# A change to a kernel

A Trainium2 kernel in raw Bass. Each change is traced through the code before it is run; then its result is given, and at the end why.

## The inputs

From the reference program:

~~~python
D_MODEL = 1024
BATCH = 1
SEQ = 256
DEPTH = 2
DEC_BATCH = 8
DEC_SEQ = 4
PAST_LEN = 1024
PAGE_SIZE = 128
SGU_GROUPS = 4
SGU_GROUP_DIM = D_MODEL // 8
SGU_DIM = SGU_GROUPS * SGU_GROUP_DIM
CHUNK = 128
MOBA_HEADS = 8
MOBA_HEAD_DIM = D_MODEL // 16
MOBA_DIM = MOBA_HEADS * MOBA_HEAD_DIM
MOBA_BLOCK = 256
MOBA_TOPK = 3
MOBA_Q_CHUNK = 32
MEM_LEN = 256
MEM_HEADS = 4
MEM_HEAD_DIM = D_MODEL // 8
MEM_DIM = MEM_HEADS * MEM_HEAD_DIM
D_FF = ((8 * D_MODEL // 3 + 255) // 256) * 256
ROPE_THETA = 10000.0
NORM_EPS = 1e-6
MASK_VALUE = -1e30
IN_SPLITS = [SGU_DIM, 2 * SGU_DIM, 2 * SGU_DIM + MOBA_DIM, 2 * SGU_DIM + 2 * MOBA_DIM, 2 * SGU_DIM + 3 * MOBA_DIM, 2 * SGU_DIM + 3 * MOBA_DIM + MEM_DIM]
IN_COLS = IN_SPLITS[-1] + 3 * D_MODEL
kernel_name = "hybrid_gmlp_moba_memory_decoder_step"
~~~

The reference program's inputs, by name, type and shape:

~~~text
x_prompt: float32 [1, 256, 1024]
x_sample: float32 [8, 4, 1024]
mem_prompt: float32 [1, 256, 1024]
cache_k: float32 [2, 80, 128, 8, 64]
cache_v: float32 [2, 80, 128, 8, 64]
cache_mem_k: float32 [2, 8, 256, 4, 128]
cache_mem_v: float32 [2, 8, 256, 4, 128]
page_table: int32 [8, 8]
ffn1_norm: float32 [2, 1024]
ffn1_w1: float32 [2, 1024, 2816]
ffn1_w3: float32 [2, 1024, 2816]
ffn1_w2: float32 [2, 2816, 1024]
mix_norm: float32 [2, 1024]
w_in: float32 [2, 1024, 6144]
sgu_ln_g: float32 [2, 512]
sgu_ln_b: float32 [2, 512]
sgu_w: float32 [2, 4, 128, 128]
sgu_b: float32 [2, 4, 128]
mem_norm: float32 [2, 1024]
w_mem_kv: float32 [2, 1024, 1024]
w_a_out: float32 [2, 512, 1024]
w_b_out: float32 [2, 512, 1024]
w_c_out: float32 [2, 512, 1024]
w_o: float32 [2, 1024, 1024]
ffn2_norm: float32 [2, 1024]
ffn2_w1: float32 [2, 1024, 2816]
ffn2_w3: float32 [2, 1024, 2816]
ffn2_w2: float32 [2, 2816, 1024]
final_norm: float32 [1024]
~~~

## The kernel

This version passes the check below. Parts that the changes do not touch are left out, as marked.

~~~python
from contextlib import ExitStack
import numpy as np
import concourse.bass as bass
from concourse import mybir
F32 = mybir.dt.float32
F32R = mybir.dt.float32r
I32 = mybir.dt.int32
ALU = mybir.AluOpType
ACT = mybir.ActivationFunctionType
AX = mybir.AxisListType
P = 128
D = 1024
KD = D // P
SEQ, DEC_B, DEC_T = 256, 8, 4
NS = DEC_B * DEC_T
T = SEQ + NS
DEPTH = 2
FF = 2816
KF = FF // P
W = 256
SGU = 512
GATE0 = 3072
MEM = 256
PAST = 1024
PAGE = 128
HD = 64
# ... lines 27 to 30 left out
UP = FF // W
C_ID = 0
C_COS, C_SIN = 128, 128 + T
C_CAUSAL = C_SIN + T
# ... lines 35 to 42 stand in the diff
    c = np.zeros((P, C_ALL), np.float32)
    p = np.arange(P)
    c[:, C_ID:C_ID + P] = np.eye(P)
    pos = np.concatenate([np.arange(SEQ), np.tile(PAST + np.arange(DEC_T), DEC_B)]).astype(np.float32)
    half = HD // 2
    inv = np.float32(10000.0) ** (-np.arange(half, dtype=np.float32) * np.float32(2.0) / np.float32(HD))
    ang = pos[None, :] * inv.astype(np.float32)[p % half][:, None]
    c[:, C_COS:C_COS + T] = np.cos(ang.astype(np.float64))
    c[:, C_SIN:C_SIN + T] = np.sin(ang.astype(np.float64)) * np.where(p % HD < half, -1.0, 1.0)[:, None]
    key = np.arange(SEQ)
    c[:, C_CAUSAL:C_CAUSAL + P] = np.where(key[None, :P] <= p[:, None], 0.0, NEG)
    c[:, C_CAUSAL + P:C_CAUSAL + 384] = np.where(key[None, :] <= p[:, None] + P, 0.0, NEG)
    k = np.arange(NS)
    for g in range(2):
# ... lines 57 to 65 stand in the diff
LAYER_UNITS = 224
U_MEM, U_QK, U_SLOT, U_GA, U_BRB, U_WO, U_FFN2 = 68, 76, 84, 100, 140, 148, 156
DOWN_NK = [8, 8, 6]
SLOT_TILES = [8, 9, 2, 3, 0, 1, 10, 11]
def gate_steps():
# ... lines 71 to 73 left out
    return (pair("A", 0) + pair("A", 1) + [("a", 0, None)] + pair("A", 2) + [("a", 1, None)] + pair("A", 3) + [("a", 2, None)]
            + [("C", 0, 0)] + a3 + [("C", 0, 1)] + pair("C", 1) + [("c", 0, None)] + pair("C", 2) + [("c", 1, None)]
            + pair("C", 3) + [("c", 2, None)] + pair("B", 0) + pair("B", 1) + [("B", 2, 0)] + c3 + [("B", 2, 1)] + pair("B", 3))
STEPS = gate_steps()
# ... lines 78 to 100 left out
    for kind, g, h in STEPS:
# ... lines 102 to 150 left out
def turn_of(h):
    return h % 3 if h < 8 else h % 2
def bank_uses():
# ... lines 154 to 161 stand in the diff
            u += [("mpT", 3)] if n == 7 else []
            u += [("mo0", 3)] if n == 9 else []
            u += [("mo1", 3)] if n == 11 else []
# ... lines 165 to 184 left out
def tiled(w):
    depth, rows, cols = w.shape
    return np.ascontiguousarray(w.reshape(depth, rows // P, P, cols // W, W).transpose(0, 3, 2, 1, 4))
def build(nc, A):
# ... lines 189 to 197 left out
    def sb(name, shape, dt=F32):
        return at(name, shape, dt, room(int(np.prod(shape[1:])) * 4))
    def sem(name):
        return st.enter_context(nc.semaphore(name))
# ... lines 202 to 216 left out
    cst = sb("consts", [P, C_ALL])
# ... lines 218 to 220 left out
    u_t = sb("u_T", [P, 4, T])
    gv = sb("gv_T", [P, 4, T])
# ... lines 223 to 227 left out
    rows_a = sb("rows_a", [P, 3, 512])
    vrows_at = base[0]
    vrows = sb("v_rows", [P, 3, 512])
    mkT = sb("mk_T", [P, 4, MEM])
    mvrow = sb("mv_rows", [P, 2, 512])
    wmT = sb("sgu_wT", [P, 4, P])
    sgb = sb("sgu_bias", [P, 4, P])
    sil_at = base[0]
    sil = sb("sil", [P, 2, T])
    hf = sb("hf", [P, 2, T])
    scaled = sb("scaled", [P, 2, T])
# ... lines 239 to 245 stand in the diff
    ones = ones_t[:]
    eps_t = sb("eps", [P, 1])
    soft2 = sb("soft2", [P, 2, 256])
    soft_at = base[0]
    soft = [sb(f"soft{i}", [P, 2, 256]) for i in range(2)] + [soft2]
    ptp = [sb(f"probs_T{i}", [P, 4, P]) for i in range(2)]
    ptp.append(at("probs_T2", [P, 4, P], F32, u_at + 4608))
    tail_hi, tail_lo = hh_at + 8 * T * 4, hl_at + 8 * T * 4
    S = at("scores", [P, 2, 1056], F32, tail_lo)
# ... lines 255 to 280 left out
    res = st.enter_context(nc.psum_tensor("res", [P, 4, 512], F32))
# ... lines 282 to 284 left out
    raw_loaded = [sem(f"raw_loaded{u}") for u in range(NR)]
    first_raw, first_hi, first_lo = sem("first_unit_raw"), sem("first_unit_hi"), sem("first_unit_lo")
    hi_done, lo_done, w_used = sem("hi_done"), sem("lo_done"), sem("w_used")
    evac = [sem(f"evac{s}") for s in range(2)]
    x_ready, nh_ready, norm_ready = sem("x_ready"), sem("norm_hi_ready"), sem("norm_ready")
    sq_ready, sqs_ready = sem("squares_ready"), sem("square_sums_ready")
    nf_ready, mixh_ready, mixn_ready = sem("mix_norm_f32"), sem("mix_norm_hi"), sem("mix_norm_ready")
    memsum_ready = sem("memsum_ready")
    memsq_ready, memn_ready, mem_hi, mem_lo = sem("memsq_ready"), sem("memn_ready"), sem("mem_hi_ready"), sem("mem_lo_ready")
    sil_ready, hh_ready, h_ready = sem("sil_ready"), sem("h_hi_ready"), sem("h_ready")
    rope_q, rope_k, qbd_zero, qbd_ready = sem("rope_q"), sem("rope_k"), sem("qbd_zero"), sem("qbd_ready")
    ln_sum, xc_ready, lnsq_ready, vn_ready = sem("ln_sum"), sem("xc_ready"), sem("lnsq_ready"), sem("vn_ready")
# ... lines 297 to 303 stand in the diff
    s_max, s_exp, ms_max = sem("past_max"), sem("past_exp"), sem("mem_max")
    filled = [sem(f"bank_filled{b}") for b in range(4)]
    emptied = [sem(f"bank_emptied{b}") for b in range(4)]
    page_loaded = {b: sem(f"page_loaded_{b}") for b in HOME_NAMES}
    pool_loaded = {b: sem(f"pool_loaded_{b}") for b in HOME_NAMES}
    def loaded(q):
        return (pool_loaded if by_pool(q) else page_loaded)[HOMES[q]]
    quad_used = sem("quad_used")
    dve_step, act_step = sem("dve_step"), sem("act_step")
    ld_x = [sem(f"ld_x{g}") for g in range(4)]
    ld_const, ld_gain, ld_mem, ld_page, ld_sw, ld_sb = (sem(n) for n in (
        "ld_const", "ld_gain", "ld_mem", "ld_page_ids", "ld_sgu_w", "ld_sgu_b"))
    out_mk, out_mv, out_vn, out_k, out_v, out_y = (sem(n) for n in ("out_mk", "out_mv", "out_vn", "out_k", "out_v", "out_y"))
    banks, fills = number_banks()
    def bk(name):
        return gb[:, banks[name][0], :]
    def fill(name):
        return filled[banks[name][0]], fills[name]
# ... lines 322 to 325 left out
    def empty(name):
        return emptied[banks[name][0]], banks[name][1]
# ... lines 328 to 331 left out
    def filled_of(name):
        return filled[banks[name][0]]
    def emptied_of(name):
        return emptied[banks[name][0]]
# ... lines 336 to 340 left out
    def _(pe):
# ... lines 342 to 344 left out
        def claim(name):
            b, n = banks[name]
            claimed[b] += 1
            assert claimed[b] == n, name
            if n > 1:
                pe.wait_ge(emptied[b], n - 1)
        def drained(name):
            pe.wait_ge(*empty(name))
        def half(s, h, nk, moving, n=T, begin=None, end=None, ready=None):
# ... lines 354 to 363 left out
            for c, k in order:
# ... lines 365 to 370 left out
                for j, (w_, m_) in enumerate(((a, hi), (a, lo), (b, hi))):
                    mm = pe.matmul(res[:, 2 * s + c, 0:n], w_, m_, start=begin and k == 0 and j == 0,
                                   stop=end and k == kh - 1 and j == 2)
            mm.then_inc(w_used, 1)
# ... lines 375 to 378 left out
        def mem_rows(s):
# ... lines 380 to 382 left out
            for h in range(2):
                i = unit[0]
                pe.wait_ge(lo_done, i + 1)
                for t in range(2):
                    for k in range(4):
                        a, b = mem_h[:, 4 * h + k, t * P:(t + 1) * P], mem_l[:, 4 * h + k, t * P:(t + 1) * P]
                        w_h, w_l = whi[i % NH][:, k, :], wlo[i % NR][:, k, :]
                        for j, (m_, w_) in enumerate(((a, w_h), (b, w_h), (a, w_l))):
                            mm = pe.matmul(res[:, 2 * s + t, 0:W], m_, w_, start=h == 0 and k == 0 and j == 0,
                                           stop=h == 1 and k == 3 and j == 2)
                mm.then_inc(w_used, 1)
# ... lines 394 to 396 left out
        def sum_of(name, src, n, *ready):
            claim(name)
            pe.wait_ge(*ready)
            pe.matmul(bk(name)[:, 0:n], ones, src[:, 0, 0:n], start=True, stop=True).then_inc(filled_of(name), 1)
# ... lines 401 to 420 left out
        def transposes(name, src, dst_cols):
            claim(name)
            for d, i_ in zip(dst_cols, src):
                mm = pe.transpose(d, i_, ident[0:i_.shape[0], 0:i_.shape[0]])
            mm.then_inc(filled_of(name), 1)
# ... lines 426 to 428 left out
        def rows(name, src, t):
            c0, m = t * P, (P if t < 2 else NS)
            transposes(name, [src[:, c, c0:c0 + m] for c in range(4)], [bk(name)[0:m, c * P:(c + 1) * P] for c in range(4)])
        def key_quad(L, q, q_, name, col):
            b, use = quad_use(L, q)
            pe.wait_ge(loaded(q), 64 * use)
            for c in range(4):
                for e in range(4):
                    mm = pe.matmul(bk(name)[32 * e:32 * e + 32, col:col + P], q_[:, c, e, :],
                                   page[b][e][:, c * P:(c + 1) * P], start=c == 0, stop=c == 3)
            mm.then_inc(quad_used, 1)
        def value_quad(L, q, probs, name, begin, end):
            b, use = quad_use(L, q)
            pe.wait_ge(loaded(q), 64 * use)
            for e in range(4):
                mm = pe.matmul(bk(name)[32 * e:32 * e + 32, :], probs[:, 32 * e:32 * e + 32], page[b][e][:],
                               start=begin, stop=end)
            mm.then_inc(quad_used, 1)
        def mix(L):
# ... lines 448 to 475 left out
            pe.wait_ge(evac[0], RES * L + RES_FFN + RES_MEM + 3)
            pe.wait_ge(evac[1], RES * L + RES_FFN + RES_MEM + 3)
            rows(f"vr0.{L}", work, 0)
# ... lines 479 to 488 stand in the diff
                keys(i)
            pe.wait_ge(rope_k, L + 1)
            pe.wait_ge(qbd_ready, 3 * L + 2)
            claim(f"newS.{L}")
            for G in range(2):
                for c in range(4):
                    mm = pe.matmul(bk(f"newS.{L}")[:, G * NS:(G + 1) * NS], qbd[G][:, c, :, :], qk[:, 4 + c, SEQ:T],
                                   start=c == 0, stop=c == 3)
            mm.then_inc(filled_of(f"newS.{L}"), 1)
# ... lines 498 to 504 left out
            sum_of(f"ln2.{L}", lnsq, T, ln_sum, 2 * L + 2)
# ... lines 506 to 508 left out
            probs_T(L, 0, "b", 1)
            w_in_half(21)
            probs_T(L, 0, "n", 2)
            pe.wait_ge(vn_ready, L + 1)
# ... lines 513 to 519 stand in the diff
            def spatial(g):
# ... lines 521 to 532 stand in the diff
        def probs_T(L, G, part, i):
            if part == "n":
                transposes(f"pTn{G}.{L}", [S[:, G, PAST:PAST + NS]], [bk(f"pTn{G}.{L}")[0:NS, 0:P]])
            else:
# ... lines 537 to 541 left out
        def gates(L, spatial):
            def pair_scores(n):
                claim(f"S{n}.{L}")
                claim(f"S{n + 1}.{L}")
                for qt in range(2):
                    for i in range(2):
                        f = slice(HD * i, HD * i + HD)
                        mm = pe.matmul(bk(f"S{n + i}.{L}")[:, qt * P:(1 + 2 * qt) * P], qk[f, n // 2, qt * P:(qt + 1) * P],
                                       qk[f, 4 + n // 2, 0:(1 + qt) * P], start=True, stop=True)
                        if qt:
                            mm.then_inc(filled_of(f"S{n + i}.{L}"), 1)
            def mem_scores(n):
                nm = f"S{n}.{L}"
                claim(nm)
                for qt in range(2):
                    mm = pe.matmul(bk(nm)[:, qt * 256:(qt + 1) * 256], cq[:, n - 8, qt * P:(qt + 1) * P], mkT[:, n - 8, :],
                                   start=True, stop=True)
                mm.then_inc(filled_of(nm), 1)
# ... lines 560 to 566 left out
            def pair_out(n):
                nm = f"O{n}.{L}"
                drained(f"PT{n + 1}.{L}")
                claim(nm)
                for t in range(2):
                    for i in range(2):
                        mm = pe.matmul(bk(nm)[HD * i:HD * i + HD, t * P:SEQ], vrows[:, t, (n + i) * HD:(n + i + 1) * HD],
                                       ptp[turn_of(n + i)][:, 2 * t:2 + t, :], start=t == 0, stop=t == 1)
                mm.then_inc(filled_of(nm), 1)
            def mem_out(n):
                pt, nm, c = ptp[turn_of(n)], f"O{n}.{L}", n - 8
                drained(f"PT{n}.{L}")
                claim(nm)
                for t in range(2):
                    mm = pe.matmul(bk(nm)[:, 0:SEQ], mvrow[:, t, c * P:(c + 1) * P], pt[:, 2 * t:2 * t + 2, :],
                                   start=t == 0, stop=t == 1)
                mm.then_inc(filled_of(nm), 1)
            for t in range(3):
                drained(f"vr{t}.{L}")
            def values(n):
                G, j = n // 8, n % 8
                if j == 0:
                    claim(f"oG{G}.{L}")
                    for part in "abn":
                        drained(f"pT{part}{G}.{L}")
                    pe.matmul(bk(f"oG{G}.{L}"), PT[:, 8, :], vrows[:, 2, :], start=True, stop=False)
                value_quad(L, Q_V + n, PT[:, j, :], f"oG{G}.{L}", False, j == 7)
            for n in range(N_STEPS):
                kind, g, h = STEPS[n]
# ... lines 596 to 602 left out
                else:
                    pe.wait_ge(y_lo, 3 * L + (1 if kind == "a" else 2))
# ... lines 605 to 613 left out
                if n == 7:
                    drained(f"ms.{L}")
                    transposes(f"mpT.{L}", [smem[:, i, t * P:(t + 1) * P] for i in range(2) for t in range(2)],
                               [bk(f"mpT.{L}")[:, i * P:(i + 1) * P] for i in range(4)])
                if n in (9, 11):
                    i = (n - 9) // 2
                    if n == 9:
                        drained(f"mpT.{L}")
# ... lines 622 to 624 left out
                if n in (12, 13):
                    i = n - 12
                    drained(f"mo{i}.{L}")
# ... lines 628 to 659 left out
        for L in range(DEPTH):
# ... lines 661 to 667 left out
        for k in (6, 7):
            pe.wait_ge(sq_ready, 4 * 3 * DEPTH + k - 2)
            mm = pe.matmul(bk("rsf")[:, 0:T], ones, work[:, k, :], start=False, stop=k == 7)
        mm.then_inc(filled_of("rsf"), 1)
    @block.scalar
    def _(act):
# ... lines 674 to 676 left out
        def wait(sem_value):
            act.wait_ge(*sem_value)
# ... lines 679 to 764 left out
        act.dma_start(gains[:], A["gains"]).then_inc(ld_gain, 16)
        act.wait_ge(ones_ready, 1)
# ... lines 767 to 779 left out
        def mix(L):
# ... lines 781 to 808 left out
            def rows_out(nm, buf, t):
                m_ = P if t < 2 else NS
                wait(fill(f"{nm}{t}.{L}"))
                act.activation(buf[0:m_, t, :], bk(f"{nm}{t}.{L}")[0:m_, :], ACT.Copy).then_inc(emptied_of(f"{nm}{t}.{L}"), 1)
# ... lines 813 to 835 left out
            act.activation(lnsq[:], gv[:], ACT.Square, scale=SGU ** -0.5).then_inc(lnsq_ready, 1)
            slot(11)
            take(v + 11, 1, u_t[:, 2:4, :], ACT.Gelu)
            deviation(f"ln2.{L}")
# ... lines 840 to 843 left out
            take(v + 13, 0, cq[:, 0:2, :], ACT.Copy)
            act.wait_ge(pt_zero, L + 1)
            past_probs(L, 0, "n")
# ... lines 847 to 854 stand in the diff
        def past_probs(L, G, part):
            nm = f"pT{part}{G}.{L}"
            wait(fill(nm))
            if part == "n":
                act.activation(PT[0:NS, 8, :], bk(nm)[0:NS, 0:P], ACT.Copy).then_inc(emptied_of(nm), 1)
            else:
                i = "ab".index(part)
                act.activation(PT[:, 4 * i:4 * i + 4, :], bk(nm).rearrange("p (j m) -> p j m", j=4), ACT.Copy)\
                    .then_inc(emptied_of(nm), 1)
        def high(j, src):
            act.activation(hh[:, 4 * j:4 * j + 4, :], src, ACT.Copy).then_inc(y_hi, 1)
        def gates(L):
            branches = tiles[1]
            for n in range(N_STEPS + 1):
                if n:
                    kind, g, h = STEPS[n - 1]
                    u = LAYER_UNITS * L + step_unit(n - 1)
                    if kind in "AC":
                        if h == 0:
                            hi(u + 4)
                        else:
# ... lines 876 to 883 stand in the diff
                        if h == 1:
                            take(u, g % 2, sig_b[g // 2][:, 2 * (g % 2):2 * (g % 2) + 2, :], ACT.Sigmoid)
                        hi(u + 4)
                    else:
                        tiles[1] += 1
                        hi(u + 4)
                        hi(u + 5)
                if 2 <= n <= HEADS + 1:
                    m = n - 2
                    nm = f"PT{m}.{L}"
                    k = 3 if m < 8 else 4
                    wait(fill(nm))
                    act.activation(ptp[turn_of(m)][:, 0:k, :],
                                   bk(nm)[:, 0:k * P].rearrange("p (k m) -> p k m", k=k), ACT.Copy)\
                        .then_inc(emptied_of(nm), 1)
                if n < HEADS:
                    act.wait_ge(p_max, HEADS * L + n + 1)
# ... lines 901 to 908 left out
                if n == 6:
# ... lines 910 to 913 left out
                    a.then_inc(emptied_of(f"ms.{L}"), 1)
                if n == 7:
                    wait(fill(f"mpT.{L}"))
                    act.activation(mem_pt[:], bk(f"mpT.{L}").rearrange("p (j m) -> p j m", j=4), ACT.Copy)\
                        .then_inc(emptied_of(f"mpT.{L}"), 1)
                if n == 14:
                    wait(empty(f"moT1.{L}"))
# ... lines 921 to 928 left out
                if n == 30:
                    wait(empty(f"oT1.{L}"))
# ... lines 931 to 944 left out
        for L in range(DEPTH):
# ... lines 946 to 953 left out
    def _(dve):
# ... lines 955 to 958 left out
        def wait(sem_value):
            dve.wait_ge(*sem_value)
        def step(ins):
            ins.then_inc(dve_step, 1)
            steps[0] += 1
            dve.wait_ge(dve_step, steps[0])
# ... lines 965 to 986 left out
        def low(k, F, gain):
            dve.wait_ge(nh_ready, 8 * F + k + 1)
            dve.scalar_tensor_tensor(nl[:, k, :], x[:, k, :], gains[:, gain + k:gain + k + 1], nh[:, k, :].bitcast(F32),
                                     ALU.mult, ALU.subtract).then_inc(norm_ready, 1)
# ... lines 991 to 1001 left out
        def inverse_deviation(name):
            wait(empty(name))
            to, std = (mrstd, mrstd) if name == "memsum.0" else (rstd, sqs)
            step(dve.reciprocal(to[:], std[:]))
        def ffn(L, f, u0, gain):
# ... lines 1007 to 1011 left out
            for i in range(UP):
# ... lines 1013 to 1023 left out
                dve.tensor_tensor(scaled[:], rs(0), both(rstd[:]), ALU.mult).then_inc(evac[0], 1)
                if F == 0 and i == 3:
# ... lines 1026 to 1028 left out
                    dve.tensor_tensor(memsq[:, 0, :], memsq[:, 0, :], memsq[:, 1, :], ALU.add).then_inc(memsum_ready, 1)
# ... lines 1030 to 1033 left out
                if f == 1 and 6 <= i <= 9:
                    for k in (2 * i - 12, 2 * i - 11):
# ... lines 1036 to 1040 left out
                        dve.scalar_tensor_tensor(mem_l[:, k, :], memn[:, k, :],
                                                 gains[:, L * 8 + G_MEM + k:L * 8 + G_MEM + k + 1],
                                                 mem_h[:, k, :].bitcast(F32), ALU.mult, ALU.subtract).then_inc(mem_lo, 1)
# ... lines 1044 to 1049 left out
                dve.tensor_tensor(hf[:], scaled[:], rs(1), ALU.mult).then_inc(evac[1], 1)
# ... lines 1051 to 1077 left out
        def mix(L):
# ... lines 1079 to 1101 left out
            normal_low(1)
            lo(m + 8)
            lo(m + 9)
            normal_low(2)
# ... lines 1106 to 1112 stand in the diff
            tiles[1] += 2
            q = LAYER_UNITS * L + U_QK
            cosb = cst[:, C_COS:C_COS + T].unsqueeze(1).broadcast_to([P, 4, T])
            sinb = cst[:, C_SIN:C_SIN + T].unsqueeze(1).broadcast_to([P, 4, T])
            def rope_sin(o, shifted):
                dve.wait_ge(shifted, 128 * (L + 1))
                step(dve.tensor_tensor(qk[:, o:o + 4, :], qk[:, o:o + 4, :], sinb, ALU.mult))
            def rope_cos(o, done_):
                step(dve.tensor_tensor(work[:, o:o + 4, :], work[:, o:o + 4, :], cosb, ALU.mult))
                dve.tensor_tensor(qk[:, o:o + 4, :], qk[:, o:o + 4, :], work[:, o:o + 4, :], ALU.add).then_inc(done_, 1)
# ... lines 1123 to 1145 left out
            def key_scores(G, half):
# ... lines 1147 to 1149 left out
                dve.tensor_scalar(blk, bk(nm), SC_MOBA, None, ALU.mult).then_inc(emptied_of(nm), 1)
                wait(empty(nm))
# ... lines 1152 to 1169 left out
            slot(2)
            rope_cos(4, rope_k)
            slot(3)
# ... lines 1173 to 1185 stand in the diff
            tiles[0] += 1
            tiles[1] += 1
            taken(0)
            taken(1)
            step(dve.tensor_tensor(scaled[:], gv[:, 0:2, :], gv[:, 2:4, :], ALU.add))
            dve.tensor_tensor(scaled[:, 0, :], scaled[:, 0, :], scaled[:, 1, :], ALU.add).then_inc(ln_sum, 1)
            nm = f"newS.{L}"
            wait(fill(nm))
# ... lines 1194 to 1196 left out
            i.then_inc(emptied_of(nm), 1)
            wait(empty(nm))
# ... lines 1199 to 1202 left out
            wait(fill(nm))
            dve.scalar_tensor_tensor(gv[:], bk(nm)[:, 0:T].unsqueeze(1).broadcast_to([P, 4, T]), -1.0 / SGU, gv[:],
                                     ALU.mult, ALU.add).then_inc(emptied_of(nm), 1)
            wait(empty(nm))
# ... lines 1207 to 1210 left out
            dve.tensor_tensor(lnsq[:, 0, :], lnsq[:, 0, :], lnsq[:, 1, :], ALU.add).then_inc(ln_sum, 1)
# ... lines 1212 to 1218 left out
            i.then_inc(vn_ready, 1)
# ... lines 1220 to 1235 left out
        def y_low(L, j, nth, src):
            dve.wait_ge(y_hi, 3 * L + nth)
            dve.tensor_tensor(hl[:, 4 * j:4 * j + 4, :], src, hh[:, 4 * j:4 * j + 4, :].bitcast(F32), ALU.subtract)\
                .then_inc(y_lo, 1)
        def gates(L, select):
            def spatial(g):
                nm = f"sgu{g}.{L}"
                tmp = scaled[:, g % 2, :]
# ... lines 1244 to 1256 stand in the diff
                k = g + (0 if kind == "a" else 4)
# ... lines 1258 to 1263 stand in the diff
                    dve.tensor_tensor(scaled[:], gsil[k % 2][:], rs(1), ALU.mult).then_inc(evac[1], 1)
                    dve.wait_ge(evac[1], tiles[1])
                    step(dve.tensor_tensor(to, to, scaled[:], ALU.add))
            def mem_rows(g):
                dve.wait_ge(quad_used, QUADS * L + Q_MV + 2 * g + 2)
                dve.tensor_scalar(S[:, 0, 512 * (1 - g):512 * (2 - g)], bk(f"mo{g}.{L}"), col(70 + g), None, ALU.mult)\
                    .then_inc(emptied_of(f"mo{g}.{L}"), 1)
            def own(nm, G):
                wait(fill(nm))
# ... lines 1273 to 1277 left out
                i.then_inc(emptied_of(nm), 1)
            def rows_of(G):
# ... lines 1280 to 1283 left out
                dve.tensor_scalar(S[:, G, 0:512], bk(f"oG{G}.{L}"), col(60 + G), None, ALU.mult)\
                    .then_inc(emptied_of(f"oG{G}.{L}"), 1)
            gates_before = tiles[0]
            for n in range(N_STEPS + 1):
                if n - 1 in PAIR_OUT:
                    m = PAIR_OUT[n - 1]
                    wait(fill(f"O{m}.{L}"))
                    dve.tensor_copy(qk[:, m // 2, 0:SEQ], bk(f"O{m}.{L}")[:, 0:SEQ]).then_inc(emptied_of(f"O{m}.{L}"), 1)
                if 11 <= n <= HEADS + 2:
                    nm = f"O{n - 3}.{L}"
                    wait(fill(nm))
                    dve.tensor_copy(cq[:, n - 11, 0:SEQ], bk(nm)[:, 0:SEQ]).then_inc(emptied_of(nm), 1)
                if n in (13, 14):
                    h = n - 13
                    nm = f"moT{h}.{L}"
                    wait(fill(nm))
                    dve.tensor_copy(cq[:, :, SEQ + 16 * h:SEQ + 16 * h + 16].rearrange("p c (b t) -> p c b t", b=4),
                                    own_heads(nm)[:, :, :, 0:4]).then_inc(emptied_of(nm), 1)
                if n < 8 and n % 2 == 0:
                    for h in (n, n + 1):
                        nm, o = f"S{h}.{L}", 4 * turn_of(h)
                        flat = soft[turn_of(h)][:].rearrange("p q k -> p (q k)")
                        wait(fill(nm))
                        if h >= 3:
                            wait(fill(f"PT{h - 3}.{L}"))
                        dve.scalar_tensor_tensor(flat[:, 0:384], bk(nm)[:, 0:384], SC_MOBA, mask, ALU.mult, ALU.add)\
                            .then_inc(emptied_of(nm), 1)
                        wait(empty(nm))
                        dve.tensor_reduce(stat[:, o:o + 1], flat[:, 0:P], AX.X, ALU.max, negate=True)
                        dve.tensor_reduce(stat[:, o + 1:o + 2], flat[:, P:384], AX.X, ALU.max, negate=True).then_inc(p_max, 1)
                if 8 <= n < HEADS:
                    nm, sm, o = f"S{n}.{L}", soft[turn_of(n)], 4 * turn_of(n)
                    wait(fill(nm))
                    wait(fill(f"PT{n - 2}.{L}"))
                    dve.tensor_scalar(sm[:].rearrange("p q k -> p (q k)"), bk(nm), SC_MEM, None, ALU.mult)\
                        .then_inc(emptied_of(nm), 1)
                    wait(empty(nm))
# ... lines 1321 to 1331 left out
                if n:
                    kind, g, h = STEPS[n - 1]
# ... lines 1334 to 1337 left out
                    elif kind == "B":
                        lo(u + 4)
                        tiles[g % 2] += h
                    else:
                        done(u + 1)
                        product(g, kind)
                        lo(u + 4)
# ... lines 1345 to 1350 stand in the diff
                    i.then_inc(ya_ready, 1)
                if n == 3:
                    y_low(L, 0, 1, u_t[:])
                if n == 5:
                    dve.wait_ge(quad_used, QUADS * L + Q_MK + 4)
                    step(dve.tensor_reduce(col(64, 2), bk(f"ms.{L}").rearrange("p (g k) -> p g k", g=2), AX.X, ALU.max,
                                           negate=True))
                    dve.tensor_scalar(col(66, 2), col(64, 2), SC_MEM, None, ALU.mult).then_inc(ms_max, 1)
                if n == 7:
                    wait(empty(f"ms.{L}"))
# ... lines 1361 to 1379 left out
            for g in range(4):
# ... lines 1381 to 1385 left out
                dve.tensor_tensor(scaled[:], sig_b[g // 2][:, 2 * s:2 * s + 2, :], rs(s), ALU.mult).then_inc(evac[s], 1)
# ... lines 1387 to 1390 left out
                to = acc[:, 2 * g:2 * g + 2, :]
                dve.tensor_tensor(to, to, scaled[:], ALU.add).then_inc(m_f, 1)
# ... lines 1393 to 1404 left out
        for L in range(DEPTH):
# ... lines 1406 to 1410 left out
        for g in range(4):
            dve.wait_ge(xg_ready, 2 * g + 2)
            y = yout[:, 2 * g:2 * g + 2, :]
            dve.tensor_tensor(y, y, both(rstd[:]), ALU.mult).then_inc(nf_ready, 1)
    @block.sync
    def _(sp):
        nc.disable_value_cache = True
        def load(n):
            name, t, k0, kh = UNITS[n % LAYER_UNITS]
            if n >= NR:
                sp.wait_ge(w_used, n - NR + 1)
# ... lines 1422 to 1430 left out
        def quad(L, q):
            b = HOMES[q]
            if user_before(L, q):
                sp.wait_ge(quad_used, user_before(L, q))
            if Q_MK <= q < Q_V:
                cache, i = (cache_mk, q - Q_MK) if q < Q_MV else (cache_mv, q - Q_MV)
                src = [cache[L, 4 * (i // 2) + e, i % 2] for e in range(4)]
            else:
                cache, i = (cache_k, q - Q_K) if q < Q_MK else (cache_v, q - Q_V)
                ids = held[i]
                src = [cache[L, ids[e]] for e in range(4)]
            for e in range(4):
                sp.dma_start(page[b][e][:], src[e]).then_inc(page_loaded[b], 16)
# ... lines 1444 to 1447 left out
        for g in range(4):
            sp.dma_start(x[:, 2 * g:2 * g + 2, :], A["x_T"][:, 2 * g:2 * g + 2, :]).then_inc(ld_x[g], 16)
            if g == 0:
                sp.dma_start(wraw[0][:, 0:2, :], wt["ffn1_w1"][0, 0][:, 0:2, :]).then_inc(first_raw, 16)
                sp.dma_start(wraw[0][:, 2:4, :], wt["ffn1_w1"][0, 0][:, 2:4, :]).then_inc(raw_loaded[0], 16)
# ... lines 1453 to 1456 left out
        sp.wait_ge(ld_page, 16)
        for L in range(DEPTH):
            b = LAYER_UNITS * L
            for n in range(b + NR if L == 0 else b + NR, b + U_MEM):
                load(n)
                if L == 0 and n == 10:
                    sp.dma_start(memn[:], A["mem_T"]).then_inc(ld_mem, 16)
                if L == 0 and n == 14:
                    sp.dma_start(cst[:], A["const"]).then_inc(ld_const, 16)
                if L == 0 and n in (16, 20, 24, 28):
                    held += ids_of(n // 2 - 8, 2)
# ... lines 1468 to 1473 stand in the diff
                quads_after(L, n - b)
            for n in range(U_MEM, U_BRB):
                load(b + n)
                if n == load_after(2):
                    sp.wait_ge(w_used, b + U_MEM)
                if n == load_after(Q_V + 3):
                    sp.wait_ge(w_used, b + step_unit(13))
                if n == load_after(Q_V + 4):
                    sp.wait_ge(*fill(f"O11.{L}"))
# ... lines 1483 to 1486 left out
        for g in range(4):
            sp.wait_ge(nf_ready, 4 * DEPTH + g + 1)
            sp.dma_start(A["y"][:, 2 * g:2 * g + 2, :], yout[:, 2 * g:2 * g + 2, :]).then_inc(out_y, 16)
        sp.wait_ge(out_y, 64)
    nc.disable_value_cache = False
    @block.gpsimd
# ... lines 1493 to 1499 stand in the diff
        def zero(L, nth):
            for g in range(2):
                i = pool.memset(qbd[g][:], 0.0)
# ... lines 1503 to 1514 left out
        for L in range(DEPTH):
# ... lines 1516 to 1521 left out
            pool.dma_start(A["new_mk"][L], mkT[:]).then_inc(out_mk, 16)
            pool.wait_ge(evac[0], r + RES_MEM)
            pool.wait_ge(evac[1], r + RES_MEM)
            pool.dma_start(A["new_mv"][L].rearrange("(t p) f -> p t f", p=P), mvrow[:]).then_inc(out_mv, 16)
# ... lines 1526 to 1534 left out
            pool.dma_start(A["new_k"][L], qk[:, 4:8, :]).then_inc(out_k, 16)
            for q in (8, 9, 10):
                quad(L, q, cache_k)
            for t in range(3):
                pool.wait_ge(*empty(f"vr{t}.{L}"))
            pool.dma_start(A["new_v_p"][L].rearrange("(t p) f -> p t f", p=P), vrows[:, 0:2, :]).then_inc(out_v, 16)
# ... lines 1541 to 1550 stand in the diff
            for q in range(Q_V + 8, QUADS):
                quad(L, q, cache_v)
        pool.wait_ge(out_mk, 16 * DEPTH)
        pool.wait_ge(out_mv, 16 * DEPTH)
        pool.wait_ge(out_k, 16 * DEPTH)
        pool.wait_ge(out_v, 32 * DEPTH)
        pool.wait_ge(out_vn, 16 * DEPTH)
    nc.disable_value_cache = False
    st.close()
ROWS_ONLY = ("cache_v", "cache_mem_v", "page_table", "sgu_b")
# ... lines 1561 to 1567 stand in the diff
    a = {n: tiled(np.asarray(inputs[n])) for n in TILED}
    a.update({n: np.asarray(inputs[n]) for n in ROWS_ONLY})
    a["x_T"] = feature_major(np.concatenate([np.asarray(inputs["x_prompt"]).reshape(SEQ, D),
                                             np.asarray(inputs["x_sample"]).reshape(NS, D)]))
    a["mem_T"] = feature_major(np.asarray(inputs["mem_prompt"]).reshape(MEM, D))
    a["gains"] = np.concatenate([np.asarray(inputs[n]).reshape(k, P) for n, _, k in GAINS]).T
    k = np.asarray(inputs["cache_k"])
    a["cache_k"] = k.reshape(DEPTH, k.shape[1], PAGE, 4, P).transpose(0, 1, 4, 3, 2).reshape(DEPTH, k.shape[1], P, 4 * PAGE)
# ... lines 1576 to 1581 stand in the diff
    import concourse.bacc as _bacc
    from concourse.bass_utils import run_bass_kernel_spmd as _run
    nc = _bacc.Bacc("TRN2", target_bir_lowering=False, num_devices=1)
    arrays, args = {}, {}
    for name, a in laid_out(inputs).items():
        arrays[f"in_{name}"] = a
        args[name] = nc.dram_tensor(f"in_{name}", a.shape, mybir.dt.from_np(a.dtype), kind="ExternalInput").ap()
    for name, shape in _OUTS:
        args[name] = nc.dram_tensor(f"out_{name}", shape, F32, kind="ExternalOutput").ap()
    build(nc, args)
    r = _run(nc, [arrays], core_ids=[0])
    o = {name: np.asarray(r.results[0][f"out_{name}"]).reshape(shape) for name, shape in _OUTS}
    y = o["y"].transpose(2, 1, 0).reshape(T, D)
    k = o["new_k"].transpose(0, 3, 2, 1).reshape(DEPTH, T, 8, HD)
    mk = o["new_mk"].transpose(0, 3, 2, 1).reshape(DEPTH, 1, MEM, 4, P)
# ... lines 1597 to 1600 stand in the diff
~~~

## The check

Each version is built for the chip and then run in the instruction-level simulator with its race detector on. The run must end, and the outputs must be finite and agree with the reference within bounds. A version can fail by a data race, a semaphore race, a deadlock, NaN or inf, wrong values, a read of memory that it has not written, or a refusal by the build. The simulator fills memory that was never written with NaN and refuses most reads of bytes that still belong to an earlier tile.

## Change 1, to the kernel above

~~~diff
--- before.py
+++ after.py
@@ -35,8 +35,7 @@
 C_NEWMASK = C_CAUSAL + 384
 C_TRIL = C_NEWMASK + 64
 C_REP = C_TRIL + 128
-C_BD = C_REP + 32
-C_BLOCKW = C_BD + 32
+C_BLOCKW = C_REP
 C_ALL = C_BLOCKW + 4
 G_FFN1, G_MIX, G_FFN2, G_MEM, G_FINAL, G_LNG, G_LNB, G_ALL = 0, 16, 32, 48, 64, 72, 80, 88
 def constants():
@@ -57,9 +56,6 @@
         ok = (k[None, :] // DEC_T == 4 * g + p[:, None] // 32) & (k[None, :] % DEC_T <= p[:, None] % DEC_T)
         c[:, C_NEWMASK + 32 * g:C_NEWMASK + 32 * g + 32] = np.where(ok, 0.0, NEG)
     c[:, C_TRIL:C_TRIL + P] = p[:, None] <= p[None, :]
-    for j in range(DEC_T):
-        c[j, C_REP + np.arange(NS)[np.arange(NS) % DEC_T == j]] = 1.0
-    c[:NS, C_BD:C_BD + NS] = (k[:, None] // DEC_T == k[None, :] // DEC_T)
     c[:, C_BLOCKW:C_BLOCKW + 4] = np.arange(1, 5)
     return c
 HEADS = 12
@@ -154,8 +150,8 @@
     def layer(L):
         u = [("rs1", 0)] + ([("memsum", 1)] if L == 0 else []) + [("rsm", 0)]
         u += [("kS0", 0), ("vr0", 2), ("vr1", 3), ("kS1", 1),
-              ("vr2", 2), ("rep", 3), ("newS", 2), ("kS2", 0), ("ln1", 3), ("ln2", 3), ("pTa0", 2), ("pTb0", 3),
-              ("pTn0", 1), ("kS3", 1), ("vn0", 2), ("vn1", 3), ("vn2", 2), ("sgu0", 3)]
+              ("vr2", 2), ("newS", 2), ("kS2", 0), ("ln1", 3), ("ln2", 3), ("pTa0", 2), ("pTb0", 3),
+              ("pTn0", 1), ("kS3", 1), ("vn0", 2), ("vn1", 3), ("sgu0", 2)]
         for n in range(HEADS + 2):
             u += [("S0", 0), ("S1", 2), ("sgu1", 1), ("sgu2", 3), ("sgu3", 2)] if n == 0 else []
             u += [("ms", 3)] if n == 4 else []
@@ -239,7 +235,9 @@
     rstd_at = base[0]
     rstd = sb("rstd", [P, T])
     sqs = sb("square_sums", [P, T])
-    bd = sb("sgu_blockdiag", [P, 4, NS])
+    w4 = sb("sgu_w_first", [P, DEC_T, 4, DEC_T])
+    mixed = sb("sample_mixed", [P, 4, DEC_B, DEC_T])
+    mixed_j = sb("sample_product", [P, 4, DEC_B, DEC_T])
     stat = sb("stat", [P, 96])
     ptab = sb("page_ids", [1, DEC_B * 8], I32)
     ones_t = sb("ones", [P, P])
@@ -297,7 +295,7 @@
     sgw_ready, ya_ready, y_hi, y_lo = sem("sgu_w_masked"), sem("ya_ready"), sem("y_hi"), sem("y_lo")
     m_f, m_hi, m_lo = sem("merged"), sem("merged_hi"), sem("merged_lo")
     pt_zero = sem("new_probs_zero")
-    ones_ready, ra_zero = sem("ones_ready"), sem("new_rows_zero")
+    ones_ready = sem("ones_ready")
     q_shifted, k_shifted = sem("q_shifted"), sem("k_shifted")
     xg_ready = sem("x_gain_ready")
     p_max, p_exp, p_nrm = sem("row_max"), sem("probs_exp"), sem("probs_normal")
@@ -479,10 +477,6 @@
             rows(f"vr1.{L}", work, 1)
             w_in_half(13)
             rows(f"vr2.{L}", work, 2)
-            pe.wait_ge(sgw_ready, L + 1)
-            claim(f"rep.{L}")
-            pe.matmul(bk(f"rep.{L}")[0:NS, 0:16].rearrange("p (g i) -> p g i", g=4), cst[:, C_REP:C_REP + NS],
-                      wmT[:, :, 0:4], start=True, stop=True).then_inc(filled_of(f"rep.{L}"), 1)
             w_in_half(14)
             w_in_half(15)
             for i in range(4, 8):
@@ -513,7 +507,6 @@
             rows(f"vn0.{L}", gv, 0)
             rows(f"vn1.{L}", gv, 1)
             w_in_half(22)
-            rows(f"vn2.{L}", gv, 2)
             w_in_half(23)
             for i in range(12, 16):
                 keys(i)
@@ -521,12 +514,11 @@
                 nm = f"sgu{g}.{L}"
                 claim(nm)
                 for t in range(2):
-                    pe.matmul(bk(nm)[:, t * P:(t + 1) * P], rows_a[:, t, g * P:(g + 1) * P], wmT[:, g, :],
-                              start=True, stop=True)
-                pe.matmul(bk(nm)[:, SEQ:T], rows_a[:, 2, g * P:(g + 1) * P], bd[:, g, :],
-                          start=True, stop=True).then_inc(filled_of(nm), 1)
-            drained(f"rep.{L}")
-            for t in range(3):
+                    mm = pe.matmul(bk(nm)[:, t * P:(t + 1) * P], rows_a[:, t, g * P:(g + 1) * P], wmT[:, g, :],
+                                   start=True, stop=True)
+                mm.then_inc(filled_of(nm), 1)
+            pe.wait_ge(sgw_ready, L + 1)
+            for t in range(2):
                 drained(f"vn{t}.{L}")
             spatial(0)
             gates(L, spatial)
@@ -847,8 +839,6 @@
             rows_out("vn", rows_a, 0)
             rows_out("vn", rows_a, 1)
             slot(14)
-            act.wait_ge(ra_zero, L + 1)
-            rows_out("vn", rows_a, 2)
             slot(15)
             take(v + 15, 1, cq[:, 2:4, :], ACT.Copy)
             gates(L)
@@ -876,8 +866,6 @@
                             k = g + (0 if kind == "A" else 4)
                             if k >= 2:
                                 act.wait_ge(evac[1], branches + k - 1)
-                            if k == 1:
-                                act.wait_ge(out_vn, 16 * (L + 1))
                             take(u, 0, gsil[k % 2][:], ACT.Sigmoid)
                             hi(u + 4)
                     elif kind == "B":
@@ -1106,7 +1094,7 @@
             normal_low(3)
             lo(m + 10)
             lo(m + 11)
-            dve.wait_ge(ld_sw, 16 * (L + 1))
+            dve.wait_ge(ld_sw, 32 * (L + 1))
             tril = cst[:, C_TRIL:C_TRIL + P].unsqueeze(1).broadcast_to([P, 4, P])
             dve.tensor_tensor(wmT[:], wmT[:], tril, ALU.mult).then_inc(sgw_ready, 1)
             tiles[0] += 2
@@ -1173,13 +1161,6 @@
             key_scores(0, 0)
             slot(4)
             slot(5)
-            rep = f"rep.{L}"
-            wait(fill(rep))
-            for g in range(4):
-                src = bk(rep)[0:NS, 4 * g:4 * g + 4].unsqueeze(1).broadcast_to([NS, DEC_B, DEC_T])
-                msk = cst[0:NS, C_BD:C_BD + NS].rearrange("p (b i) -> p b i", b=DEC_B)
-                i = dve.tensor_tensor(bd[0:NS, g, :].rearrange("p (b i) -> p b i", b=DEC_B), src, msk, ALU.mult)
-            i.then_inc(emptied_of(rep), 1)
             slot(6)
             slot(7)
             key_scores(0, 1)
@@ -1244,13 +1225,23 @@
                 wait(fill(nm))
                 dve.tensor_tensor(tmp[:, 0:SEQ].rearrange("p (t i) -> p t i", t=2),
                                   bk(nm)[:, 0:SEQ].rearrange("p (t i) -> p t i", t=2),
-                                  sgb[:, g, :].unsqueeze(1).broadcast_to([P, 2, P]), ALU.add)
-                dve.tensor_tensor(tmp[:, SEQ:T].rearrange("p (b i) -> p b i", b=DEC_B),
-                                  bk(nm)[:, SEQ:T].rearrange("p (b i) -> p b i", b=DEC_B),
-                                  sgb[:, g, 0:DEC_T].unsqueeze(1).broadcast_to([P, DEC_B, DEC_T]), ALU.add)\
-                    .then_inc(emptied_of(nm), 1)
+                                  sgb[:, g, :].unsqueeze(1).broadcast_to([P, 2, P]), ALU.add).then_inc(emptied_of(nm), 1)
                 wait(empty(nm))
-                return dve.tensor_tensor(u_t[:, g, :], u_t[:, g, :], tmp, ALU.mult)
+                return dve.tensor_tensor(u_t[:, g, 0:SEQ], u_t[:, g, 0:SEQ], tmp[:, 0:SEQ], ALU.mult)
+            def by_token(a, j0=0):
+                return a.rearrange("p g (b t) -> p g b t", b=DEC_B)[:, :, :, j0:DEC_T]
+            def sample_gating():
+                v, u = by_token(gv[:, :, SEQ:T]), by_token(u_t[:, :, SEQ:T])
+                for j in range(DEC_T):
+                    n = DEC_T - j
+                    to = mixed_j if j else mixed
+                    step(dve.tensor_tensor(to[:, :, :, j:], v[:, :, :, j:j + 1].broadcast_to([P, 4, DEC_B, n]),
+                                           w4[:, j, :, j:].unsqueeze(2).broadcast_to([P, 4, DEC_B, n]), ALU.mult))
+                    if j:
+                        step(dve.tensor_tensor(mixed[:, :, :, j:], mixed[:, :, :, j:], mixed_j[:, :, :, j:], ALU.add))
+                step(dve.tensor_tensor(mixed[:], mixed[:], sgb[:, :, 0:DEC_T].unsqueeze(2).broadcast_to([P, 4, DEC_B, DEC_T]),
+                                       ALU.add))
+                dve.tensor_tensor(u, u, mixed[:], ALU.mult)
             dve.wait_ge(ld_sb, 16 * (L + 1))
             mask = cst[:, C_CAUSAL:C_CAUSAL + 384]
             def product(g, kind):
@@ -1258,6 +1249,8 @@
                 dve.wait_ge(evac[0], gates_before + k + 1)
                 to = acc[:, 2 * g:2 * g + 2, :]
                 tiles[1] += 1
+                if g == 2 and kind == "a":
+                    dve.wait_ge(out_vn, 16 * (L + 1))
                 if kind == "a":
                     dve.tensor_tensor(to, gsil[k % 2][:], rs(1), ALU.mult).then_inc(evac[1], 1)
                 else:
@@ -1345,6 +1338,7 @@
                         lo(u + 5)
                 if n == 0:
                     spatial(0)
+                    sample_gating()
                 if n == 1:
                     for part in (1, 2, 3):
                         i = spatial(part)
@@ -1468,6 +1462,8 @@
                 if n == b + 28:
                     sp.dma_start(sgb[:], A["sgu_b"][L].unsqueeze(0).broadcast_to([P, 4, P])).then_inc(ld_sb, 16)
                     sp.dma_start(wmT[:], A["sgu_w"][L]).then_inc(ld_sw, 16)
+                    sp.dma_start(w4[:].rearrange("p j g i -> p (j g i)"),
+                                 A["sgu_w4"][L].unsqueeze(0).broadcast_to([P, 64])).then_inc(ld_sw, 16)
                 if L and n == b + load_after(0):
                     sp.wait_ge(out_vn, 16 * L)
                     sp.wait_ge(out_v, 32 * L)
@@ -1493,7 +1489,6 @@
     def _(pool):
         nc.disable_value_cache = True
         pool.memset(epsc, EPS)
-        pool.memset(bd[:], 0.0)
         pool.memset(vrows[:, 2, :], 0.0)
         pool.memset(ones, 1.0).then_inc(ones_ready, 1)
         pool.dma_start(ptab[:], A["page_table"].rearrange("(o b) j -> o (b j)", o=1)).then_inc(ld_page, 16)
@@ -1541,10 +1536,8 @@
             pool.dma_start(A["new_v_s"][L], vrows[0:NS, 2, :]).then_inc(out_v, 16)
             for q in range(11, 16):
                 quad(L, q, cache_k)
-            pool.wait_ge(*fill(f"ln2.{L}"))
-            pool.memset(rows_a[:, 2, :], 0.0).then_inc(ra_zero, 1)
-            pool.wait_ge(*empty(f"vn2.{L}"))
-            pool.dma_start(A["new_sv"][L], rows_a[0:NS, 2, :]).then_inc(out_vn, 16)
+            pool.wait_ge(vn_ready, L + 1)
+            pool.dma_start(A["new_sv"][L], gv[:, :, SEQ:T]).then_inc(out_vn, 16)
             pool.wait_ge(quad_used, QUADS * L + Q_MK)
             pool.wait_ge(*fill(f"newS.{L}"))
             zero(L, 1)
@@ -1561,7 +1554,7 @@
 GAINS = (("ffn1_norm", G_FFN1, 16), ("mix_norm", G_MIX, 16), ("ffn2_norm", G_FFN2, 16), ("mem_norm", G_MEM, 16),
          ("final_norm", G_FINAL, 8), ("sgu_ln_g", G_LNG, 8), ("sgu_ln_b", G_LNB, 8))
 _OUTS = [("y", (P, KD, T)), ("new_k", (DEPTH, P, 4, T)), ("new_v_p", (DEPTH, SEQ, 512)), ("new_mk", (DEPTH, P, 4, MEM)),
-         ("new_mv", (DEPTH, MEM, 512)), ("new_v_s", (DEPTH, NS, 512)), ("new_sv", (DEPTH, NS, 512))]
+         ("new_mv", (DEPTH, MEM, 512)), ("new_v_s", (DEPTH, NS, 512)), ("new_sv", (DEPTH, P, 4, NS))]
 def feature_major(rows):
     return rows.reshape(rows.shape[0], -1, P).transpose(2, 1, 0)
 def laid_out(inputs):
@@ -1576,6 +1569,7 @@
     mk = np.asarray(inputs["cache_mem_k"])
     a["cache_mem_k"] = mk.reshape(DEPTH, DEC_B, 2, P, 4, P).transpose(0, 1, 2, 5, 4, 3).reshape(DEPTH, DEC_B, 2, P, 4 * P)
     a["sgu_w"] = np.asarray(inputs["sgu_w"]).transpose(0, 3, 1, 2)
+    a["sgu_w4"] = a["sgu_w"][:, :DEC_T, :, :DEC_T].reshape(DEPTH, -1)
     a["const"] = constants()
     return {n: np.ascontiguousarray(v) for n, v in a.items()}
 def kernel(**inputs):
@@ -1597,4 +1591,4 @@
     return (y[:SEQ].reshape(1, SEQ, D), y[SEQ:].reshape(DEC_B, DEC_T, D), k[:, :SEQ].reshape(DEPTH, 1, SEQ, 8, HD),
             o["new_v_p"].reshape(DEPTH, 1, SEQ, 8, HD), mk, o["new_mv"].reshape(DEPTH, 1, MEM, 4, P),
             k[:, SEQ:].reshape(DEPTH, DEC_B, DEC_T, 8, HD), o["new_v_s"].reshape(DEPTH, DEC_B, DEC_T, 8, HD),
-            o["new_sv"].reshape(DEPTH, DEC_B, DEC_T, 512))
+            o["new_sv"].transpose(0, 3, 2, 1).reshape(DEPTH, DEC_B, DEC_T, 512))
~~~

### Trace

1. The hunks, in order.
- Constants: `C_BD` goes, `C_BLOCKW = C_REP`, and the fills for the rep and blockdiag columns go.
- `bank_uses`: `("rep", 3)` and `("vn2", 2)` go, and `("sgu0", 3)` becomes `("sgu0", 2)`.
- SBUF: `bd` goes; `w4`, `mixed` and `mixed_j` come in.
- Semaphore `ra_zero` goes.
- PE: the rep matmul and `rows(vn2)` go. The sample matmul in `spatial` goes, and the `sgw_ready` wait moves after its definition.
- ACT: the vn2 copy and the `out_vn` wait go.
- DVE: `ld_sw` is awaited at 32 per layer and the bd block goes. `spatial` covers 0:SEQ only, `sample_gating` is new, and `out_vn` is awaited in `product`.
- SP: a second DMA on `ld_sw`, into `w4`.
- Pool: the bd and rows_a memsets go, and new_sv is stored from `gv` after `vn_ready`.
- Host: `new_sv` becomes (P,4,NS) with a transpose on return; `sgu_w4` is new.

2. Constants. `C_ALL = C_BLOCKW + 4` shrinks by 64 columns. The printed readers of `C_REP` and `C_BD` (the rep matmul and the bd block) are both removed. Filling `C_BLOCKW:C_BLOCKW+4` stays inside the array. Closed.

3. Banks in the new list for layer 0, after the rs and mem entries.
- Bank 2: vr0, vr2, newS, pTa0, vn0, sgu0, then at n=0 S1, sgu3.
- Bank 3: vr1, ln1, ln2, pTb0, vn1, then sgu2.
- Bank 0: kS0, kS2, then S0.
- Bank 1: kS1, pTn0, kS3, then sgu1.

`claim` asserts `claimed[b] == n`. PE claims vr0, vr1, vr2, newS, the ln pair, the pT parts, vn0, vn1 and sgu0. With rep and vn2 gone on both sides, no printed count is off.

4. Does sgu0's claim pass? It waits for bank 2's previous use, vn0, to be emptied. ACT's `rows_out("vn", rows_a, 0)` does that after `wait(fill(...))`. Before `spatial(0)` PE also waits `sgw_ready` at L+1 and drains vn0 and vn1. For sgw_ready, DVE waits `ld_sw` 32 and multiplies wmT by tril. All of these come from code ahead of the gates. sgu0 is therefore filled.

5. Who empties sgu0, and when? The only increment is in DVE's `spatial(g)`: `... ALU.add).then_inc(emptied_of(nm), 1)`. It is called inside DVE's `gates` under `if n == 0: spatial(0)`.

6. Who needs bank 2 next? S1 does. PE's `pair_scores(0)` starts with `claim(f"S{n}.{L}")` and `claim(f"S{n + 1}.{L}")`, both before any matmul. If the use number of sgu0 is m, S1 has m+1, so `pe.wait_ge(emptied[b], n - 1)` waits for emptied[2] >= m. That value includes sgu0's emptying. The lines that place `pair_scores(0)` among the steps are left out, but the wait belongs to the claim wherever it is called. The claim assert also forces S1 after sgu0 and before sgu3.

7. Could DVE empty sgu0 before it needs S1? Trip n=0 of the DVE loop runs in this order:
- `if n - 1 in PAIR_OUT` and `11 <= n` concern earlier results; the second is false at n=0.
- `if n < 8 and n % 2 == 0` is true, and `for h in (n, n + 1)` runs.
- h=0 does `wait(fill("S0.0"))`.
- h=1 does `wait(fill("S1.0"))`.
- Only later in the same trip comes `if n == 0: spatial(0)`.

PE issues no S0 or S1 matmul until both claims pass. The S1 claim waits for emptied[2] from sgu0. DVE stands at `wait(fill("S0.0"))`, or at the S1 wait at the latest, and `spatial(0)` lies behind it in DVE's in-order stream. DVE waits for PE and PE waits for DVE.

8. Can another engine break the cycle? `filled_of` for S0 and S1 is incremented only by the `qt` = 1 matmul in `pair_scores`. ACT's part for S0 waits on `p_max`, which DVE raises after the same fill. No printed line on ACT or Pool increments `emptied_of` for an sgu name. In the old list sgu0 sat in bank 3, whose next user was sgu2. S1 in bank 2 then followed vn2, which ACT emptied before its gates. The move to bank 2 closes the cycle.

9. `w4`. SP writes [P,64] from a 64-value row broadcast over partitions. `a["sgu_w"]` is ordered (L, j, g, i), so the slice `[:, :DEC_T, :, :DEC_T]` flattens to j, g, i and matches `[P, DEC_T, 4, DEC_T]`. Two DMAs share `ld_sw`, but DVE waits for the full 32 per layer. The Trainium skill on DMA warns about waits a later DMA can partly fill. Reissue for layer 1 comes at n = b + 28, behind waits on `w_used`. Closed.

10. `sample_gating` operands. Each product is [P,4,8,n] with n = 4, 3, 2, 1; all are SBUF fp32 starting at partition 0. j=0 writes all of `mixed`. Each later j writes `mixed_j[..., j:]`, then adds exactly that range, so nothing unwritten is read. `step` orders each same-engine dependency. Output i receives the sum over j <= i, which is the lower triangle, and then the bias. `gv` is final after the vn loop. The last multiply touches u_t SEQ:T, while `spatial` now writes only 0:SEQ, so they are disjoint.

11. new_sv. Pool waits for `vn_ready` L+1 and reads `gv[:, :, SEQ:T]`, [P,4,32], equal to the output shape. The host transpose (0,3,2,1) gives L, token, chunk, P, which is right. Which buffers alias gv, and so whether the moved `out_vn` wait covers the first overwrite, rests on omitted lines. It lies after the stop of step 7.

12. Space: bd gives back 512 B and cst 256 B; w4 takes 256 B, mixed 512 B and mixed_j 512 B. Growth is 512 B per partition. The total cannot be formed.

13. Weighing. The printed lines give a certain cycle in layer 0, at the first gate trip, on every schedule: PE's claim of S1 needs DVE's emptying of sgu0, and DVE's `spatial(0)` sits behind its wait for S0 and S1. The possible aliasing question on `gv` comes later and is only possible. The space growth is small. The forecast is that the run stops with PE and DVE waiting on each other.

Verdict before the run: it deadlocks (chance of passing: 3 in 100).

### Result

The version deadlocked.

~~~text
DeadlockException: Deadlock detected!
simulate(): machine quiescent with 37 timeline(s) still parked — deadlock:
  core 0 I-12794: parked on SemWait { wait: SyncWait { sync_type: semaphore, id: 150, ant_name: Some("row_max"), wait_mode: sem_ge_imm, wait_value: Some(1), wait_reg: None }, receive_overhead_ns: 8 }
  core 0 I-14896: parked on SemWait { wait: SyncWait { sync_type: semaphore, id: 156, ant_name: Some("bank_filled0"), wait_mode: sem_ge_imm, wait_value: Some(3), wait_reg: None }, receive_overhead_ns: 7 }
[cut]
~~~

## Trying a fix

Steps 5 to 7 found the deadlock: ACT's `row_max` wait at 1 is the one for `p_max` at n=0, and `bank_filled0` at 3 is likely DVE's wait for `S0.0`; the rest is cut. `("sgu0", 2)` sets it off, and bank 3 frees S1, since sgu0's next follower there is sgu2. A second fault lies behind it: `probs_T2` stands at `u_at + 4608`, and `u_t` holds 4 * 288 * 4 = 4608 bytes, so `ptp[2]` likely starts where `gv` does. ACT's copy of PT2 at n=4 writes 1536 bytes there, over `gv[:, 0, SEQ:T]` at bytes 1024 to 1152, which the new_sv store may still read. DVE's `out_vn` wait comes only at step 10, so ACT must wait before that copy.

~~~diff
--- before.py
+++ after.py
@@ -152,5 +152,5 @@
         u += [("kS0", 0), ("vr0", 2), ("vr1", 3), ("kS1", 1),
               ("vr2", 2), ("newS", 2), ("kS2", 0), ("ln1", 3), ("ln2", 3), ("pTa0", 2), ("pTb0", 3),
-              ("pTn0", 1), ("kS3", 1), ("vn0", 2), ("vn1", 3), ("sgu0", 2)]
+              ("pTn0", 1), ("kS3", 1), ("vn0", 2), ("vn1", 3), ("sgu0", 3)]
         for n in range(HEADS + 2):
             u += [("S0", 0), ("S1", 2), ("sgu1", 1), ("sgu2", 3), ("sgu3", 2)] if n == 0 else []
@@ -881,4 +881,6 @@
                     nm = f"PT{m}.{L}"
                     k = 3 if m < 8 else 4
+                    if m == 2:
+                        act.wait_ge(out_vn, 16 * (L + 1))
                     wait(fill(nm))
                     act.activation(ptp[turn_of(m)][:, 0:k, :],
~~~

S1 now follows vn0, which ACT empties before its gates, so DVE can pass S0 and S1 and reach `spatial(0)`; sgu2 follows sgu0 in bank 3 as before the change. The ACT wait sits in the same trip as the one removed, and Pool needs nothing from that trip to issue the store. The open risks are the 512 bytes of growth, another writer over `gv` on left-out lines, and the reload of `w4`. They weigh less than the two closed faults. Chance of passing: 84 in 100.

The patched version passed the check.

The run confirms that the cycle is gone and that no second fault stops the patched version, which was not run on a chip. The bank line cures the deadlock. The `out_vn` wait on ACT was not tested alone, and its overlap rests on the left-out definition of `u_at`. It gives up only overlap: ACT stands at m = 2 until the new_sv store has landed. The later `out_vn` wait in DVE's `product` is likely redundant now.

## Why change 1 failed

The rule comes from the code: a claim waits for the bank's previous emptying, and each engine meets its waits in program order. Before the change, vn2 stood in front of S1 in bank 2, and ACT emptied it without needing a gate score. For the second, likely fault the rule is that a buffer which a DMA still reads may be overwritten by a compute instruction only if that write is ordered after that DMA's completion. Before the change the store read `rows_a`, not `gv`.

The semaphore waits of the cycle go to the chip as written and can never be satisfied, so a chip would hang too (not run); the Trainium skill on hangs lists an unsatisfiable set of semaphore waits as a cause.

The trace in hindsight. Steps 5 to 8 decided it, and the parked waits agree with them.

Step 11 is incomplete: it leaves out the printed placement `at("probs_T2", [P, 4, P], F32, u_at + 4608)`, which points to an overlap with gv, although the definition of `u_at` is left out. Step 11 also looks only at the moved wait in `product`, which comes later than ACT's copy at m = 2.

The runs settle the cycle, not this likely race: no run had the bank line without the added wait.

To carry over. When a use is moved to another bank in a numbered bank list, find the use that now follows it and check that the engine emptying the moved use does not first wait, directly or through another engine, for that next fill. When a DMA source changes buffer, check every write that can reach the new buffer, those through placements at computed offsets included, for an order after the DMA's completion.
